# A change to a kernel

A Trainium2 kernel in Tile. Each change is traced through the code before it is run; then its result is given, and at the end why.

## The inputs

From the reference program:

~~~python
D_MODEL = 1024
BATCH = 1
SEQ = 1024
DEPTH = 1
N_HEADS = 8
N_KV_HEADS = 2
HEAD_DIM = 64
ATTN_WIDTH = N_HEADS * HEAD_DIM
CONV_CH = D_MODEL - ATTN_WIDTH
N_IDX_HEADS = 8
IDX_DIM = 64
TOPK_MAX = 256
CONV_K = 31
D_FF = 4 * D_MODEL
ROPE_THETA = 500000.0
Q_BLOCK = 128
EPS = 1e-6
SPLITS = (ATTN_WIDTH, N_KV_HEADS * HEAD_DIM, N_KV_HEADS * HEAD_DIM,
          N_IDX_HEADS * IDX_DIM, IDX_DIM, N_IDX_HEADS, 2 * CONV_CH)
D_IN = ATTN_WIDTH + 4 * N_KV_HEADS * HEAD_DIM // 2 + N_IDX_HEADS * IDX_DIM + IDX_DIM + N_IDX_HEADS + 2 * CONV_CH
kernel_name = "hybrid_dsa_conformer_adaln_layer"
_drawn_inputs = setup_inputs
def setup_inputs(seed: int = 0) -> dict:
    key = jax.random.key(seed)
    ks = jax.random.split(key, 20)
    f32 = jnp.float32
    nrm = lambda k, shp, s: jax.random.normal(k, shp, f32) * s
    x = jax.random.normal(ks[0], (BATCH, SEQ, D_MODEL), f32)
    c = jax.random.normal(ks[1], (BATCH, D_MODEL), f32)
    offset = jax.random.randint(ks[2], (BATCH, 1), 0, 1024, dtype=jnp.int32)
    positions = offset + jnp.arange(SEQ, dtype=jnp.int32)[None, :]
    return {
        "x": x,
        "c": c,
        "positions": positions,
        "w_ada": nrm(ks[3], (DEPTH, D_MODEL, 6 * D_MODEL), 0.5 * D_MODEL ** -0.5),
        "b_ada": nrm(ks[4], (DEPTH, 6 * D_MODEL), 0.01),
        "g_mix": 1.0 + nrm(ks[5], (DEPTH, D_MODEL), 0.02),
        "w_in": nrm(ks[6], (DEPTH, D_MODEL, D_IN), D_MODEL ** -0.5),
        "conv_w": nrm(ks[7], (DEPTH, CONV_K, CONV_CH), CONV_K ** -0.5),
        "conv_b": nrm(ks[8], (DEPTH, CONV_CH), 0.01),
        "conv_norm_g": 1.0 + nrm(ks[9], (DEPTH, CONV_CH), 0.02),
        "conv_norm_b": nrm(ks[10], (DEPTH, CONV_CH), 0.01),
        "w_out": nrm(ks[11], (DEPTH, D_MODEL, D_MODEL), D_MODEL ** -0.5),
        "g_mlp": 1.0 + nrm(ks[12], (DEPTH, D_MODEL), 0.02),
        "w_up": nrm(ks[13], (DEPTH, D_MODEL, D_FF), D_MODEL ** -0.5),
        "w_down": nrm(ks[14], (DEPTH, D_FF, D_MODEL), D_FF ** -0.5),
        "g_final": 1.0 + nrm(ks[15], (D_MODEL,), 0.02),
    }
def setup_inputs(seed=0):
    import zlib
    import numpy as np
    out = dict(_drawn_inputs(seed))
    spreads = {}
    factors = {'b_ada': 3.574,
     'g_mix': 8.0,
     'conv_b': 53.506,
     'conv_norm_g': 108.381,
     'conv_norm_b': 200.0,
     'g_mlp': 17.474,
     'g_final': 21.138}
    for name, (base, spread) in spreads.items():
        noise = np.random.default_rng([zlib.crc32(name.encode()), seed]).standard_normal(out[name].shape)
        drawn = base * np.exp(spread * noise) if base else spread * noise
        out[name] = __import__('jax').numpy.asarray(drawn.astype(out[name].dtype))
    for name, factor in factors.items():
        out[name] = (out[name] * factor).astype(out[name].dtype)
    return out
~~~

## The kernel

This version passes the check below. Parts that the changes do not touch are left out, as marked.

~~~python
from contextlib import ExitStack
from fractions import Fraction
import concourse.bass as bass
import concourse.tile as tile
from concourse import mybir
from concourse._compat import with_exitstack
from concourse.masks import make_identity
FT = mybir.dt.float32
FR = mybir.dt.float32r
BF = mybir.dt.bfloat16
I32 = mybir.dt.int32
U8 = mybir.dt.uint8
AF = mybir.ActivationFunctionType
OP = mybir.AluOpType
S = 1024
D = 1024
KD = D // 128
NB = S // 128
NH = 8
# ... lines 20 to 25 left out
NEG = -3.0e38
EXCL = -1.0e30
# ... lines 28 to 33 left out
C2 = _part(TWO_PI - C1, 21)
C3 = _part(TWO_PI - C1 - C2, 33)
C4 = TWO_PI - C1 - C2 - C3
INV_FREQ = [500000.0 ** (-j / 8.0) for j in range(8)]
@with_exitstack
def layer(ctx, tc, x, c, positions, w_ada, b_ada, g_mix, w_in, conv_w, conv_b,
          conv_norm_g, conv_norm_b, w_out, g_mlp, w_up, w_down, g_final, out, dump=None):
    nc = tc.nc
    V, A, P, T, SP = nc.vector, nc.scalar, nc.gpsimd, nc.tensor, nc.sync
    x, positions = x[0], positions[0]
    w_ada, w_in, conv_w, w_out, w_up, w_down = (a[0] for a in (w_ada, w_in, conv_w, w_out, w_up, w_down))
    out = out[0]
    def dbg(name, ap):
        if dump and name in dump:
            SP.dma_start(dump[name], ap)
    const = ctx.enter_context(tc.tile_pool(name="const", bufs=1))
    wpool = ctx.enter_context(tc.tile_pool(name="wpool", bufs=1))
# ... lines 51 to 58 stand in the diff
        return big.tile([128, 8, 512], FR, name="half", bufs=4)
    def bcast_row(src, off, n):
        return bass.AP(tensor=src.tensor, offset=src.offset + off, ap=[[0, 128], [1, n]])
    def mm3(ps, ah, al, bh, bl, first, last):
        T.matmul(ps, ah, bh, start=first, stop=False)
        T.matmul(ps, ah, bl, start=False, stop=False)
        T.matmul(ps, al, bh, start=False, stop=last)
# ... lines 66 to 73 stand in the diff
        v = raw[:, :nch * cols].rearrange("p (k n) -> p k n", k=nch)
        o = 0
        for s, n in srcs:
            SP.dma_start(v[:, :, o:o + n], s)
            o += n
# ... lines 79 to 88 stand in the diff
    cwT = const.tile([128, 4, CK], FT, name="cwT")
# ... lines 90 to 96 stand in the diff
                    fill=EXCL, base=0, channel_multiplier=1)
    half_c = const.tile([128, 8], FT, name="half_c")
    P.memset(half_c, -0.5)
    cond = const.tile([128, 8], FT, name="cond")
    condb, bada, gmix, gmlp = vT[:, 0:8], vT[:, 8:56], vT[:, 56:64], vT[:, 64:72]
    convb, cng, cnb = vT[:, 72:76], vT[:, 76:80], vT[:, 80:84]
    def rsqrt(dst, ms, tmp, n):
        P.tensor_tensor(dst, ms, half_c[:, :n], op=OP.pow)
        V.tensor_tensor(tmp, ms, dst, op=OP.mult)
# ... lines 106 to 128 stand in the diff
        A.activation(cond, condb, AF.Silu)
        posf = st.tile([8, 128], FT, name="posf")
        V.tensor_copy(posf, posi)
        tq = tp_tile()
        T.transpose(tq[:, 0, :8], posf, ident[:8, :8])
        posT = st.tile([128, 8], FT, name="posT")
        V.tensor_copy(posT, tq[:, 0, :8])
        ang = st.tile([128, NB, 8], FT, name="ang")
        for j in range(8):
            V.tensor_scalar(ang[:, :, j], posT, INV_FREQ[j], None, op0=OP.mult)
        m, mh, ml, rr = (st.tile([128, NB, 8], FT, name=n) for n in ("m", "mh", "ml", "rr"))
        def rint(dst, src, k):
            V.tensor_scalar(dst, src, k, MAGIC, op0=OP.mult, op1=OP.add)
            V.tensor_scalar(dst, dst, MAGIC, None, op0=OP.subtract)
        def take(n, k):
            V.scalar_tensor_tensor(rr, n, -float(k), rr, op0=OP.mult, op1=OP.add)
        rint(m, ang, float(1 / (TWO_PI * 2048)))
        rint(mh, m, 1.0 / 512)
        V.tensor_scalar(mh, mh, 512.0, None, op0=OP.mult)
# ... lines 148 to 154 left out
        take(m, C1)
        take(m, C2)
        take(mh, 2048 * C3)
        take(ml, 2048 * C3)
        take(m, C3 + C4)
        take(mh, 2048 * C4)
        take(ml, 2048 * C4)
        V.tensor_scalar(rr, rr, 3.1415925, -3.1415925, op0=OP.min, op1=OP.max)
        A.activation(sn[:, :, 0:8], rr, AF.Sin)
        A.activation(ml, rr, AF.Abs)
        V.tensor_scalar(ml, ml, -1.0, 1.5707963267948966, op0=OP.mult, op1=OP.add)
        A.activation(cs[:, :, 0:8], ml, AF.Sin)
        V.tensor_copy(sn[:, :, 8:16], sn[:, :, 0:8])
        V.tensor_copy(cs[:, :, 8:16], cs[:, :, 0:8])
        tw = tp_tile()
        for j in range(4):
            T.transpose(tw[:, j, :CK], cwr[:, j * 128:(j + 1) * 128], ident[:CK, :CK])
# ... lines 172 to 178 stand in the diff
            col = slice(g0, g0 + 4)
            V.tensor_scalar(ms[:, col], ms[:, col], 1.0 / D, EPS, op0=OP.mult, op1=OP.add)
            rsqrt(rs[:, col], ms[:, col], tmp1[:, col], 4)
        for b in range(NB):
            V.tensor_scalar(xs[b], xs[b], rs[:, b:b + 1], None, op0=OP.mult)
            for q in range(2):
                t = tp_tile()
                for j in range(4):
                    k = 4 * q + j
                    T.transpose(t[:, j, :], xs[b][:, k * 128:(k + 1) * 128], ident)
# ... lines 189 to 199 stand in the diff
        V.scalar_tensor_tensor(a1, a1, 1.0, gmix, op0=OP.add, op1=OP.mult)
        for hf in range(2):
            hT[hf] = (half_tile(), half_tile())
        for k in range(KD):
            xk = xT[:, k, :]
            V.tensor_scalar(xk, xk, a1[:, k:k + 1], sh1[:, k:k + 1], op0=OP.mult, op1=OP.add)
            for hf in range(2):
                hi, lo = hT[hf]
                A.activation(hi[:, k, :], xk[:, hf * 512:(hf + 1) * 512], AF.Copy)
                (V if (k + hf) % 2 == 0 else P).tensor_tensor(
                    lo[:, k, :], xk[:, hf * 512:(hf + 1) * 512], hi[:, k, :].bitcast(FT), op=OP.subtract)
        for k in range(KD):
            dbg("hT", xT[:, k, :]) if k == 0 else None
    def hblk(b, k, s):
        return hT[b // 4][s][:, k, (b % 4) * 128:(b % 4 + 1) * 128]
    att = ctx.enter_context(ExitStack())
    at = att.enter_context(tc.tile_pool(name="att", bufs=1, reuse_waits="tile"))
    def win(c0, n, k0, nk):
        return w_in[k0 * 128:(k0 + nk) * 128, c0:c0 + n].rearrange("(k p) n -> p k n", p=128)
    kk = [at.tile([128, 4, 192], FT, name="kk", tag="glu", bufs=2) for _ in range(2)]
    vv = at.tile([128, NB, 128], FT, name="vv")
    wi = at.tile([128, NB, 8], FT, name="wi", bufs=1)
    pieces = []
# ... lines 223 to 237 stand in the diff
        cb = cs[:, b0:b0 + nb, :] if nb > 1 else cs[:, b0, None, :].to_broadcast([128, heads, 16])
        sb = sn[:, b0:b0 + nb, :] if nb > 1 else sn[:, b0, None, :].to_broadcast([128, heads, 16])
        V.tensor_tensor(ta, n16, cb, op=OP.mult)
        V.tensor_tensor(tb_, n16, sb, op=OP.mult)
        V.tensor_tensor(n16[:, :, 0:8], ta[:, :, 0:8], tb_[:, :, 8:16], op=OP.subtract)
        V.tensor_tensor(n16[:, :, 8:16], ta[:, :, 8:16], tb_[:, :, 0:8], op=OP.add)
    def rtmp(n):
        return (at.tile([128, 8, 16], FT, name="ra", bufs=1)[:, :n, :],
                at.tile([128, 8, 16], FT, name="rb", bufs=1)[:, :n, :])
    def stack_keys(col, tag):
        hi, lo = (at.tile([128, S], FR, name="keys", tag=tag, bufs=4) for _ in range(2))
        for g0 in (0, 4):
            kt = kk[g0 // 4]
            rope(kt[:, :, col:col + 16], g0, 4, 1, *rtmp(4))
            src = kt[:, :, None, col:col + 64].to_broadcast([128, 4, 2, 64])
            nh = at.tile([128, 4, 2, 64], FR, name="nh", tag="pt", bufs=4)
            nl = at.tile([128, 4, 2, 64], FR, name="nl", tag="pt", bufs=4)
            V.tensor_copy(nh, src)
            V.tensor_tensor(nl, src, nh.bitcast(FT), op=OP.subtract)
            for n, dst in ((nh, hi), (nl, lo)):
                t = tp_tile(FR)
                for i in range(4):
                    T.transpose(t[:, i, :], n[:, i, :, :], identr)
                A.copy(dst[:, g0 * 128:(g0 + 4) * 128], t.bitcast(FT).rearrange("p a b -> p (a b)"))
        return hi, lo
    kih, kil = stack_keys(128, "y")
    ks = [stack_keys(64 * g, "ks") for g in range(2)]
    def split_heads(src, nh):
        qs = at.tile([128, 8, 2, 64], FR, name="qs", bufs=1)
        v = src.rearrange("p (h d) -> p h d", d=64)
        A.activation(qs[:, :nh, 0, :], v, AF.Copy)
        V.tensor_tensor(qs[:, :nh, 1, :], v, qs[:, :nh, 0, :].bitcast(FT), op=OP.subtract)
        qT = []
        for h0 in range(0, nh, 4):
            t = tp_tile(FR)
            for i in range(4):
                T.transpose(t[:, i, :], qs[:, h0 + i, :, :], identr)
            qq = at.tile([128, 4, 128], FR, name="qT", bufs=3)
            (A.copy if h0 == 0 else V.tensor_copy)(qq, t.bitcast(FT))
            qT += [qq[:, i, :] for i in range(4)]
        return qT
    def spans(n):
        return [(0, n)] if n <= 512 else [(0, n // 2), (n // 2, n // 2)]
# ... lines 281 to 317 stand in the diff
        for k0 in (0, 4):
            h, l = load_w([(win(1352 + 128 * j, 128, k0, 4), 128), (win(1864 + 128 * j, 128, k0, 4), 128)], 4, 256)
            w += [(h[:, i, :], l[:, i, :]) for i in range(4)]
        gl = at.tile([128, CK - 1 + S], FT, name="glu", bufs=2)
        glus[j] = gl
        P.memset(gl[:, 0:CK - 1], 0.0)
        for hf in range(2):
            ph, pl = hT[hf]
            pa, pg = mm_tile(), mm_tile()
            for o, p in ((128, pg), (0, pa)):
# ... lines 328 to 334 stand in the diff
        y = at.tile([128, S], FT, name="y", tag="y", bufs=4)
        ych[j] = y
        gl = glus[j]
        V.tensor_scalar(y, gl[:, 0:S], cwT[:, j, 0:1], convb[:, j:j + 1], op0=OP.mult, op1=OP.add)
        for tap in range(1, CK):
            V.scalar_tensor_tensor(y, gl[:, tap:tap + S], cwT[:, j, tap:tap + 1], y, op0=OP.mult, op1=OP.add)
        dbg(f"y{j}", y)
# ... lines 342 to 358 stand in the diff
            T.matmul(ps, ones, acc[:, s * 512:(s + 1) * 512], start=True, stop=True)
            V.tensor_tensor(dst[:, s * 512:(s + 1) * 512], ps, dst[:, s * 512:(s + 1) * 512], op=OP.add)
    def ada_col(part, dst):
        acc = ada_part(part)
        ps = mm_tile(8)
        for k in range(KD):
            T.matmul(ps[:, k:k + 1], acc[:, k * 128:(k + 1) * 128], ones[:, 0:1], start=True, stop=True)
        V.tensor_tensor(dst, ps, bada[:, part * 8:part * 8 + 8], op=OP.add)
    bias = {0: caus[:, 128:256], 1: caus}
    bits = const.tile([128, 8], I32, name="bits")
    flag = const.tile([128, 8], I32, name="flag")
# ... lines 370 to 382 stand in the diff
        V.tensor_scalar(bits[:, cols], flag[:, cols], -(1 << 30), None, op0=OP.bitwise_xor)
        for bit in range(30, -1, -1):
            for b in bs:
                L = (b + 1) * 128
                col = slice(b, b + 1)
                sj = at.tile([128, S], U8, name="sj", bufs=1)[:, :L]
                A.activation(sj, score[b], AF.Sign, bias=bits[:, col].bitcast(FT), accum_out=cnt[:, col])
                V.tensor_scalar(flag[:, col], cnt[:, col], float(2 * TOPK - 1 - L), float(1 << bit),
# ... lines 391 to 396 stand in the diff
            thr = thrs[:, col]
            V.tensor_scalar(thr, bits[:, col].bitcast(FT), -1.0, None, op0=OP.mult)
            count(b, thr, OP.is_gt, cnt)
            V.tensor_scalar(cnt[:, col], cnt[:, col], float(TOPK), 5.9604652e-08, op0=OP.is_ge, op1=OP.mult)
            V.tensor_scalar(thr2[:, col], thr, -1.0, None, op0=OP.mult)
            V.tensor_tensor(thr2[:, col], thr2[:, col], thr, op=OP.max)
            V.scalar_tensor_tensor(thr, thr2[:, col], cnt[:, col], thr, op0=OP.mult, op1=OP.add)
            count(b, thr, OP.is_gt, cnt)
            V.tensor_scalar(cnt[:, col], cnt[:, col], -1.0, float(TOPK), op0=OP.mult, op1=OP.add)
            e = at.tile([128, S], BF, name="e", tag="pt", bufs=4)[:, :L]
            r = at.tile([128, S], FT, name="r", tag="qs", bufs=1)[:, :L]
            V.tensor_scalar(e, score[b], thr, None, op0=OP.is_equal)
            V.tensor_tensor_scan(r, e, e, 0.0, op0=OP.add, op1=OP.bypass)
            V.scalar_tensor_tensor(e, r, cnt[:, col], e, op0=OP.is_gt, op1=OP.mult)
            V.scalar_tensor_tensor(e, score[b], thr, e, op0=OP.is_lt, op1=OP.add)
# ... lines 412 to 425 stand in the diff
            kh, kl = ks[h // 4]
            sb = at.tile([128, S], FT, name="sb", bufs=3)[:, :L]
# ... lines 428 to 434 stand in the diff
                                       op1=OP.max, accum_out=mx[:, i:i + 1])
            if len(sp) == 2:
                V.tensor_tensor(mx[:, 0:1], mx[:, 0:1], mx[:, 1:2], op=OP.max)
            V.tensor_scalar(mx[:, 2:3], mx[:, 0:1], -0.125, None, op0=OP.mult)
            A.activation(sb, sb, AF.Exp, bias=mx[:, 2:3], scale=0.125, accum_out=rsum[:, h:h + 1])
            for i0 in range(0, b + 1, 4):
                ni = min(4, b + 1 - i0)
                t = tp_tile()
                for i in range(ni):
                    T.transpose(t[:, i, :], sb[:, (i0 + i) * 128:(i0 + i + 1) * 128], ident)
                pt = at.tile([128, 4, 128], FT, name="pt", tag="pt", bufs=4)
                A.copy(pt[:, :ni, :], t[:, :ni, :])
                for i in range(ni):
                    T.matmul(po[:, h * 64:(h + 1) * 64], pt[:, i, :],
                             vv[:, i0 + i, 64 * (h // 4):64 * (h // 4) + 64],
                             start=(i0 + i == 0), stop=(i0 + i == b))
        rinv = at.tile([128, 8], FT, name="rinv", bufs=2)
        V.reciprocal(rinv, rsum)
        o = at.tile([128, 512], FT, name="o", tag="qn", bufs=2)
        V.tensor_tensor(o.rearrange("p (h d) -> p h d", d=64), po.rearrange("p (h d) -> p h d", d=64),
                        rinv[:, :, None].to_broadcast([128, 8, 64]), op=OP.mult)
        dbg(f"o{b}", o)
        t = tp_tile()
        for i in range(4):
            T.transpose(t[:, i, :], o[:, i * 128:(i + 1) * 128], ident)
        put(mix[b // 4], slice(0, 4), b, t)
    def put(pair, ks_, b, t):
        hi, lo = pair
        cols = slice((b % 4) * 128, (b % 4 + 1) * 128)
        A.copy(hi[:, ks_, cols], t)
        V.tensor_tensor(lo[:, ks_, cols], t, hi[:, ks_, cols].bitcast(FT), op=OP.subtract)
    def conv_norm(b):
        t = tp_tile()
        for j in range(4):
            T.transpose(t[:, j, :], ych[j][:, b * 128:(b + 1) * 128], ident)
        st6 = at.tile([128, 6], FT, name="st6", bufs=2)
        mv = at.tile([128, 4], FT, name="mv", bufs=2)
        V.bn_stats(st6, t.rearrange("p a b -> p (a b)"))
        V.bn_aggr(mv[:, 0:2], st6)
        V.tensor_scalar(mv[:, 1:2], mv[:, 1:2], EPS, None, op0=OP.add)
        rsqrt(mv[:, 2:3], mv[:, 1:2], mv[:, 3:4], 1)
        yn = at.tile([128, 4, 128], FT, name="yn", tag="qn", bufs=2)
        V.tensor_scalar(yn, t, mv[:, 0:1], mv[:, 2:3], op0=OP.subtract, op1=OP.mult)
        t = tp_tile()
        ys = at.tile([128, 4, 128], FT, name="ys", tag="pt", bufs=4)
        for j in range(4):
# ... lines 481 to 524 stand in the diff
        mh_, ml_ = mix[hf]
        x2 = {}
        for b in range(4):
            x2[b] = at.tile([128, D], FT, name="x2", tag="y", bufs=4)
            SP.dma_start(x2[b], x[(4 * hf + b) * 128:(4 * hf + b + 1) * 128, :])
        for n0 in range(4):
            w = []
            for k0 in (0, 4):
                h, l = load_w([(w_out[k0 * 128:(k0 + 4) * 128, n0 * 256:(n0 + 1) * 256]
                                .rearrange("(k p) n -> p k n", p=128), 256)], 4, 256)
                w += [(h[:, i, :], l[:, i, :]) for i in range(4)]
            cols = slice(n0 * 256, (n0 + 1) * 256)
            for b in range(4):
                ps = mm_tile(256)
                for k in range(KD):
                    mm3(ps, mh_[:, k, b * 128:(b + 1) * 128], ml_[:, k, b * 128:(b + 1) * 128], *w[k],
                        k == 0, k == KD - 1)
                tm = at.tile([128, 256], FT, name="tm2", tag="pt", bufs=4)
                V.tensor_tensor(tm, ps, gt1[:, cols], op=OP.mult)
                V.tensor_tensor(x2[b][:, cols], x2[b][:, cols], tm, op=OP.add)
        h2T[hf] = (half_tile(), half_tile())
        for b in range(4):
            bb = 4 * hf + b
            SP.dma_start(x2_d[bb * 128:(bb + 1) * 128, :], x2[b])
            dbg(f"x2{bb}", x2[b])
            jk = at.tile([128, S], U8, name="sj", bufs=1)
            q4 = at.tile([128, 4], FT, name="q4", bufs=2)
            A.activation(jk, x2[b], AF.Square, accum_out=q4[:, 0:1])
            V.tensor_scalar(q4[:, 1:2], q4[:, 0:1], 1.0 / D, EPS, op0=OP.mult, op1=OP.add)
            rsqrt(q4[:, 2:3], q4[:, 1:2], q4[:, 3:4], 1)
            V.tensor_scalar(x2[b], x2[b], q4[:, 2:3], None, op0=OP.mult)
            for q in range(2):
                t = tp_tile()
                hr = at.tile([128, 4, 128], FT, name="hr", tag="pt", bufs=4)
                for j in range(4):
                    k = 4 * q + j
                    T.transpose(t[:, j, :], x2[b][:, k * 128:(k + 1) * 128], ident)
# ... lines 562 to 578 stand in the diff
        w = []
        for k0 in (0, 4):
            h, l = load_w([(w_up[k0 * 128:(k0 + 4) * 128, f0:f0 + 256].rearrange("(k p) n -> p k n", p=128), 256)],
                          4, 256)
            w += [(h[:, i, :], l[:, i, :]) for i in range(4)]
        uh, ul, wd = {}, {}, {}
        for fc in range(2):
            uh[fc] = ml_.tile([128, S], FR, name="uh", bufs=3)
# ... lines 587 to 598 stand in the diff
                A.copy(uh[fc][:, cols], rl)
                V.tensor_tensor(ul[fc][:, cols], rl, uh[fc][:, cols].bitcast(FT), op=OP.subtract)
# ... lines 601 to 606 stand in the diff
                cols = slice(s * 512, (s + 1) * 512)
                for fc in range(2):
                    r = slice(b * 128, (b + 1) * 128)
                    mm3(ps, uh[fc][:, r], ul[fc][:, r], wd[fc][0][:, cols], wd[fc][1][:, cols], fc == 0, fc == 1)
                if fg == 0:
                    A.copy(acc[b][:, cols], ps)
                else:
                    V.tensor_tensor(acc[b][:, cols], ps, acc[b][:, cols], op=OP.add)
            if fg == NG - 1:
                xr = ml_.tile([128, D], FT, name="xr", bufs=2)
                SP.dma_start(xr, x2_d[b * 128:(b + 1) * 128, :])
                V.tensor_tensor(acc[b], acc[b], gt2, op=OP.mult)
                V.tensor_tensor(acc[b], acc[b], xr, op=OP.add)
                q4 = ml_.tile([128, 4], FT, name="q4", bufs=2)
                A.activation(xr, acc[b], AF.Square, accum_out=q4[:, 0:1])
                V.tensor_scalar(q4[:, 1:2], q4[:, 0:1], 1.0 / D, EPS, op0=OP.mult, op1=OP.add)
                rsqrt(q4[:, 2:3], q4[:, 1:2], q4[:, 3:4], 1)
                V.scalar_tensor_tensor(acc[b], acc[b], q4[:, 2:3], gfin, op0=OP.mult, op1=OP.mult)
                SP.dma_start(out[b * 128:(b + 1) * 128, :], acc[b])
_INS = ["x", "c", "positions", "w_ada", "b_ada", "g_mix", "w_in", "conv_w", "conv_b", "conv_norm_g",
        "conv_norm_b", "w_out", "g_mlp", "w_up", "w_down", "g_final"]
def kernel(**inputs):
# ... lines 629 to 637 left out
    args.append(nc.dram_tensor("out_0_dram", (1, S, D), FT, kind="ExternalOutput").ap())
# ... lines 639 to 642 left out
~~~

## The check

Each version is built for the chip and then run in the instruction-level simulator with its race detector on. The run must end, and the outputs must be finite and agree with the reference within bounds. A version can fail by a data race, a semaphore race, a deadlock, NaN or inf, wrong values, a read of memory that it has not written, or a refusal by the build. The simulator fills memory that was never written with NaN and refuses most reads of bytes that still belong to an earlier tile. Tile gives a tile its slot at its first write; tiles of one tag take their slots in the order in which the code first writes them, while other ready work may be reordered; a deadlock over slots is found when the kernel is built. The race detector takes semaphore waits and drains, with what follows from them, as order. Queue order serves between TensorE's matmuls and transposes, except in the row-tile case below; on another engine it does not order a compute instruction's write after an earlier compute instruction's read, whatever the distance. It also counts as data races, when nothing orders them, two engines on one PSUM bank and 32-partition quadrant, reads included; two matmuls from different row tiles of one tiling mode into one bank and quadrant; and two Pool instructions in which different Q7 cores both read or both write the same 16 partitions, the cores being counted from each operand's start partition. A wait on an engine's compute instruction covers its earlier compute instructions. Most reads of SBUF or PSUM bytes last written under another tensor's name are refused, padding included.

## Change 1, to the kernel above

~~~diff
--- before.py
+++ after.py
@@ -51,8 +51,10 @@
     big = ctx.enter_context(tc.tile_pool(name="big", bufs=1))
     dram = ctx.enter_context(tc.tile_pool(name="dram", bufs=1, space=bass.MemoryType.DRAM))
     psum = ctx.enter_context(tc.tile_pool(name="psum", bufs=1, space=bass.MemoryType.PSUM))
-    def mm_tile(n=512, dt=FT):
-        return psum.tile([128, n], dt, name="mm", bufs=5)
+    def mm_tile(n=512):
+        return psum.tile([128, n], FT, name="mm", bufs=3)
+    def mc_tile(n=512):
+        return psum.tile([128, n], FT, name="mc", bufs=2)
     def tp_tile(dt=FT):
         return psum.tile([128, 4, 128], dt, name="tp", bufs=2)
     def half_tile():
@@ -66,8 +68,9 @@
     def split_w(raw, n, lo_engine=None):
         hi = wpool.tile([128, 1024], FR, name="whi", bufs=4)
         lo = wpool.tile([128, 1024], FR, name="wlo", bufs=4)
-        A.activation(hi[:, :n], raw[:, :n], AF.Copy)
-        (lo_engine or P).tensor_tensor(lo[:, :n], raw[:, :n], hi[:, :n].bitcast(FT), op=OP.subtract)
+        with tc.high_priority(offset=3000):
+            A.activation(hi[:, :n], raw[:, :n], AF.Copy)
+            (lo_engine or P).tensor_tensor(lo[:, :n], raw[:, :n], hi[:, :n].bitcast(FT), op=OP.subtract)
         return hi, lo
     def load_w(srcs, nch, cols, lo_engine=None):
         raw = wpool.tile([128, 1024], FT, name="wraw", bufs=2)
@@ -79,10 +82,8 @@
         hi, lo = split_w(raw, nch * cols, lo_engine)
         return (hi[:, :nch * cols].rearrange("p (k n) -> p k n", k=nch),
                 lo[:, :nch * cols].rearrange("p (k n) -> p k n", k=nch))
-    ident = const.tile([128, 128], FT, name="ident")
-    make_identity(nc, ident)
     identr = const.tile([128, 128], FR, name="identr")
-    V.tensor_copy(identr, ident)
+    ident = identr.bitcast(FT)
     ones = const.tile([128, 128], FT, name="ones")
     P.memset(ones, 1.0)
     vT = const.tile([128, 84], FT, name="vT")
@@ -90,7 +91,6 @@
     cs = const.tile([128, NB, 16], FT, name="cs")
     sn = const.tile([128, NB, 16], FT, name="sn")
     modT = const.tile([128, 32], FT, name="modT")
-    gt1 = const.tile([128, D], FT, name="gt1", tag="row", bufs=1)
     caus = const.tile([128, 256], BF, name="caus")
     P.memset(caus, 0.0)
     P.affine_select(caus[:, 128:256], caus[:, 128:256], pattern=[[-1, 128]], compare_op=OP.is_ge,
@@ -106,23 +106,27 @@
         V.tensor_tensor(tmp, tmp, dst, op=OP.mult)
         V.tensor_scalar(tmp, tmp, -0.5, 1.5, op0=OP.mult, op1=OP.add)
         V.tensor_tensor(dst, dst, tmp, op=OP.mult)
+    q_d = dram.tile([S, 512], FT, name="q_d")
+    qi_d = dram.tile([S, 512], FT, name="qi_d")
+    x2_d = dram.tile([S, D], FT, name="x2_d")
     hT = {}
     with tc.tile_pool(name="start", bufs=1, reuse_waits="tile") as st:
+        idf = st.tile([128, 128], FT, name="idf")
+        make_identity(nc, idf)
+        V.tensor_copy(identr, idf)
         rows = st.tile([84, 128], FT, name="rows")
         cwr = st.tile([CK, CCH], FT, name="cwr")
         posi = st.tile([8, 128], I32, name="posi")
-        xs = [st.tile([128, D], FT, name="xs", bufs=4) for _ in range(NB)]
+        xs = [st.tile([128, D], FT, name="xs", bufs=8) for _ in range(NB)]
         SP.dma_start(rows[0:8], c.rearrange("o (k p) -> (o k) p", p=128))
         SP.dma_start(posi, positions.rearrange("(k p) -> k p", p=128))
-        for b in range(4):
+        for b in range(NB):
             SP.dma_start(xs[b], x[b * 128:(b + 1) * 128, :])
         r0 = 8
         for a, n in ((b_ada, 48), (g_mix, 8), (g_mlp, 8), (conv_b, 4), (conv_norm_g, 4), (conv_norm_b, 4)):
             A.dma_start(rows[r0:r0 + n], a.rearrange("o (k p) -> (o k) p", p=128))
             r0 += n
         A.dma_start(cwr, conv_w)
-        for b in range(4, NB):
-            SP.dma_start(xs[b], x[b * 128:(b + 1) * 128, :])
         tv = tp_tile()
         T.transpose(tv[:, 0, :84], rows, ident[:84, :84])
         V.tensor_copy(vT, tv[:, 0, :84])
@@ -172,7 +176,7 @@
         V.tensor_copy(cwT, tw[:, :, :CK])
         xT = st.tile([128, KD, S], FT, name="xT")
         ms, rs, tmp1 = (st.tile([128, 8], FT, name=n) for n in ("ms", "rs", "tmp1"))
-        junk = st.tile([128, D], BF, name="junk")
+        junk = st.tile([128, D], U8, name="junk")
         for b in range(NB):
             A.activation(junk, xs[b], AF.Square, accum_out=ms[:, b:b + 1])
         for g0 in (0, 4):
@@ -189,11 +193,13 @@
                 (V.tensor_copy if q else A.copy)(xT[:, 4 * q:4 * q + 4, b * 128:(b + 1) * 128], t)
         pa = mm_tile()
         for k in range(KD):
-            wa = st.tile([128, 2 * D], FT, name="wa", bufs=4)
-            A.dma_start(wa, w_ada[k * 128:(k + 1) * 128, 0:2 * D])
-            for j in range(16):
-                T.matmul(pa[:, j:j + 1], wa[:, j * 128:(j + 1) * 128], cond[:, k:k + 1],
-                         start=(k == 0 and j == 0), stop=(k == KD - 1 and j == 15), skip_group_check=True)
+            for part in range(2):
+                wa = st.tile([128, D], FT, name="wa", bufs=6)
+                SP.dma_start(wa, w_ada[k * 128:(k + 1) * 128, part * D:(part + 1) * D])
+                for i in range(8):
+                    j = 8 * part + i
+                    T.matmul(pa[:, j:j + 1], wa[:, i * 128:(i + 1) * 128], cond[:, k:k + 1],
+                             start=(k == 0 and j == 0), stop=(k == KD - 1 and j == 15), skip_group_check=True)
         V.tensor_tensor(modT[:, 0:16], pa[:, 0:16], bada[:, 0:16], op=OP.add)
         sh1 = modT[:, 0:8]
         a1 = modT[:, 8:16]
@@ -223,15 +229,16 @@
     for k0, nk in ((0, 3), (3, 3), (6, 2)):
         h, l = load_w([(win(512, 256, k0, nk), 256), (win(1280, 72, k0, nk), 72)], nk, 328, V if k0 < 6 else P)
         pieces += [(h[:, i, :], l[:, i, :]) for i in range(nk)]
-    for g0 in (0, 4):
-        ps = [mm_tile(328) for _ in range(4)]
+    for g0, gn in ((0, 3), (3, 3), (6, 2)):
+        ps = [mm_tile(328) for _ in range(gn)]
         for k in range(KD):
-            for i in range(4):
+            for i in range(gn):
                 mm3(ps[i], hblk(g0 + i, k, 0), hblk(g0 + i, k, 1), *pieces[k], k == 0, k == KD - 1)
-        for i in range(4):
-            A.copy(kk[g0 // 4][:, i, 0:128], ps[i][:, 0:128])
+        for i in range(gn):
+            kt = kk[(g0 + i) // 4][:, (g0 + i) % 4, :]
+            A.copy(kt[:, 0:128], ps[i][:, 0:128])
             V.tensor_copy(vv[:, g0 + i, :], ps[i][:, 128:256])
-            A.copy(kk[g0 // 4][:, i, 128:192], ps[i][:, 256:320])
+            A.copy(kt[:, 128:192], ps[i][:, 256:320])
             V.tensor_scalar(wi[:, g0 + i, :], ps[i][:, 320:328], float(NH ** -0.5), None, op0=OP.mult)
     def rope(v3, b0, nb, heads, ta, tb_):
         n16 = v3
@@ -281,37 +288,41 @@
     order = [7, 6, 5, 4, 3, 2]
     score = {b: at.tile([128, S], FT, name="sb", bufs=3)[:, :(b + 1) * 128] if b > 5 else
              at.tile([128, (b + 1) * 128], FT, name=f"score{b}") for b in order}
-    for g in range(2):
-        w = []
-        for k0 in (0, 4):
-            h, l = load_w([(win(768 + 256 * g, 256, k0, 4), 256)], 4, 256)
-            w += [(h[:, i, :], l[:, i, :]) for i in range(4)]
-        for b in order:
-            ps = mm_tile(256)
-            for k in range(KD):
-                mm3(ps, hblk(b, k, 0), hblk(b, k, 1), *w[k], k == 0, k == KD - 1)
-            qn = at.tile([128, 512], FT, name="qn", bufs=2)[:, :256]
-            A.copy(qn, ps)
-            rope(qn.rearrange("p (h d) -> p h d", d=64)[:, :, 0:16], b, 1, 4, *rtmp(4))
-            qT = split_heads(qn, 4)
-            for i in range(4):
-                wcol = wi[:, b, 4 * g + i:4 * g + i + 1]
-                for s0, n in spans((b + 1) * 128):
-                    ps = mm_tile(n)
-                    T.matmul(ps, qT[i], kih[:, s0:s0 + n], start=True, stop=False)
-                    T.matmul(ps, qT[i], kil[:, s0:s0 + n], start=False, stop=True)
-                    rl = at.tile([128, 512], FT, name="rl", tag="pt", bufs=4)[:, :n]
-                    A.activation(rl, ps, AF.Relu, scale=0.125)
-                    sc = score[b][:, s0:s0 + n]
-                    if g == 0 and i == 0:
-                        V.tensor_scalar(sc, rl, wcol, None, op0=OP.mult)
-                    else:
-                        V.scalar_tensor_tensor(sc, rl, wcol, sc, op0=OP.mult, op1=OP.add)
-            if g == 1:
-                d = score[b][:, b * 128:(b + 1) * 128]
-                P.affine_select(d, d, pattern=[[-1, 128]], compare_op=OP.is_ge, fill=NEG, base=0,
-                                channel_multiplier=1)
-                dbg(f"score{b}", score[b])
+    def proj_heads(c0, blocks, dst):
+        for g in range(2):
+            w = []
+            for k0 in (0, 4):
+                h, l = load_w([(win(c0 + 256 * g, 256, k0, 4), 256)], 4, 256)
+                w += [(h[:, i, :], l[:, i, :]) for i in range(4)]
+            for b in blocks:
+                ps = mm_tile(256)
+                for k in range(KD):
+                    mm3(ps, hblk(b, k, 0), hblk(b, k, 1), *w[k], k == 0, k == KD - 1)
+                qe = at.tile([128, 512], FT, name="qe", tag="fe", bufs=2)[:, :256]
+                A.copy(qe, ps)
+                rope(qe.rearrange("p (h d) -> p h d", d=64)[:, :, 0:16], b, 1, 4, *rtmp(4))
+                SP.dma_start(dst[b * 128:(b + 1) * 128, 256 * g:256 * g + 256], qe)
+    def load_heads(src, b):
+        qn = at.tile([128, 512], FT, name="qn", bufs=2)
+        SP.dma_start(qn, src[b * 128:(b + 1) * 128, :])
+        return split_heads(qn, 8)
+    def index_scores(b):
+        qT = load_heads(qi_d, b)
+        for h in range(NH):
+            for s0, n in spans((b + 1) * 128):
+                ps = mc_tile(n)
+                T.matmul(ps, qT[h], kih[:, s0:s0 + n], start=True, stop=False)
+                T.matmul(ps, qT[h], kil[:, s0:s0 + n], start=False, stop=True)
+                rl = at.tile([128, 512], FT, name="rl", tag="pt", bufs=4)[:, :n]
+                A.activation(rl, ps, AF.Relu, scale=0.125)
+                sc = score[b][:, s0:s0 + n]
+                if h == 0:
+                    V.tensor_scalar(sc, rl, wi[:, b, h:h + 1], None, op0=OP.mult)
+                else:
+                    V.scalar_tensor_tensor(sc, rl, wi[:, b, h:h + 1], sc, op0=OP.mult, op1=OP.add)
+        d = score[b][:, b * 128:(b + 1) * 128]
+        P.affine_select(d, d, pattern=[[-1, 128]], compare_op=OP.is_ge, fill=NEG, base=0, channel_multiplier=1)
+        dbg(f"score{b}", score[b])
     ych, glus = {}, {}
     def glu_chunk(j):
         w = []
@@ -328,7 +339,7 @@
                 for k in range(KD):
                     h, l = w[k]
                     mm3(p, h[:, o:o + 128], l[:, o:o + 128], ph[:, k, :], pl[:, k, :], k == 0, k == KD - 1)
-            sg = at.tile([128, 512], FT, name="sg", tag="pt", bufs=4)
+            sg = at.tile([128, 512], FT, name="sg", tag="fe", bufs=2)
             A.activation(sg, pg, AF.Sigmoid)
             V.tensor_tensor(gl[:, CK - 1 + hf * 512:CK - 1 + (hf + 1) * 512], pa, sg, op=OP.mult)
     def conv_chunk(j):
@@ -342,17 +353,14 @@
     def ada_part(part):
         acc = at.tile([128, D], FT, name="acc", tag="y", bufs=4)
         for k in range(KD):
-            wa = wpool.tile([128, D], FT, name="wraw", bufs=2)
+            wa = acc if k == 0 else at.tile([128, D], FT, name="wa", tag="y" if k % 2 else "sb",
+                                            bufs=4 if k % 2 else 3)
             SP.dma_start(wa, w_ada[k * 128:(k + 1) * 128, part * D:(part + 1) * D])
-            if k == 0:
-                P.tensor_scalar(acc, wa, cond[:, 0:1], None, op0=OP.mult)
-            else:
-                tm = at.tile([128, D], FT, name="tm", tag="y", bufs=4)
-                P.tensor_scalar(tm, wa, cond[:, k:k + 1], None, op0=OP.mult)
-                P.tensor_tensor(acc, acc, tm, op=OP.add)
+            P.tensor_scalar(wa, wa, cond[:, k:k + 1], None, op0=OP.mult)
+            if k:
+                P.tensor_tensor(acc, acc, wa, op=OP.add)
         return acc
-    def ada_row(part, dst, pool, tag):
-        acc = ada_part(part)
+    def ada_row(part, dst, acc):
         SP.dma_start(dst, bcast_row(b_ada, part * D, D))
         for s in range(2):
             ps = mm_tile()
@@ -370,13 +378,13 @@
     cnt = const.tile([128, 8], FT, name="cnt")
     thrs = const.tile([128, 8], FT, name="thrs")
     thr2 = const.tile([128, 8], FT, name="thr2")
-    def topk(bs):
+    def count(b, thr, op, dst):
+        jk = at.tile([128, S], U8, name="jk", bufs=1)[:, :(b + 1) * 128]
+        V.tensor_scalar(jk, score[b], thr, 0.0, op0=op, op1=OP.add, accum_out=dst[:, b:b + 1])
+    def search(bs):
         n = len(bs)
         c0 = bs[-1]
         cols = slice(c0, c0 + n)
-        def count(b, thr, op, dst):
-            jk = at.tile([128, S], U8, name="jk", bufs=1)[:, :(b + 1) * 128]
-            V.tensor_scalar(jk, score[b], thr, 0.0, op0=op, op1=OP.add, accum_out=dst[:, b:b + 1])
         for b in bs:
             count(b, 0.0, OP.is_ge, cnt)
         V.tensor_scalar(flag[:, cols], cnt[:, cols], float(TOPK), -1.0, op0=OP.is_lt, op1=OP.mult)
@@ -391,6 +399,7 @@
                                 op0=OP.is_lt, op1=OP.mult)
                 V.scalar_tensor_tensor(bits[:, col], bits[:, col], (1 << (bit - 1)) if bit else 0, flag[:, col],
                                        op0=OP.bitwise_xor, op1=OP.bitwise_xor)
+    def select(bs):
         for b in bs:
             L = (b + 1) * 128
             col = slice(b, b + 1)
@@ -412,14 +421,10 @@
             bt = at.tile([128, L], BF, name=f"bias{b}") if b > 5 else score[b].bitcast(BF)[:, :L]
             V.tensor_scalar(bt, e, EXCL, None, op0=OP.mult)
             bias[b] = bt
-    q_d = dram.tile([S, 512], FT, name="q_d")
-    x2_d = dram.tile([S, D], FT, name="x2_d")
     mix = {}
     def attention(b):
         L = (b + 1) * 128
-        qn = at.tile([128, 512], FT, name="qn", bufs=2)
-        SP.dma_start(qn, q_d[b * 128:(b + 1) * 128, :])
-        qT = split_heads(qn, 8)
+        qT = load_heads(q_d, b)
         po = psum.tile([128, 512], FT, name="po")
         rsum = at.tile([128, 8], FT, name="rsum", bufs=2)
         for h in range(NH):
@@ -428,7 +433,7 @@
             mx = at.tile([128, 4], FT, name="mx", bufs=4)
             sp = spans(L)
             for i, (s0, n) in enumerate(sp):
-                ps = mm_tile(n)
+                ps = mc_tile(n)
                 T.matmul(ps, qT[h], kh[:, s0:s0 + n], start=True, stop=False)
                 T.matmul(ps, qT[h], kl[:, s0:s0 + n], start=False, stop=True)
                 V.tensor_tensor_reduce(sb[:, s0:s0 + n], ps, bias[b][:, s0:s0 + n], 1.0, NEG, op0=OP.add,
@@ -481,44 +486,37 @@
             T.transpose(t[:, j, :], yn[:, j, :], ident)
             A.activation(ys[:, j, :], t[:, j, :], AF.Silu, bias=cnb[:, j:j + 1], scale=cng[:, j:j + 1])
         put(mix[b // 4], slice(4, 8), b, ys)
-    def q_proj():
-        for g in range(2):
-            w = []
-            for k0 in (0, 4):
-                h, l = load_w([(win(256 * g, 256, k0, 4), 256)], 4, 256)
-                w += [(h[:, i, :], l[:, i, :]) for i in range(4)]
-            for b in range(NB):
-                ps = mm_tile(256)
-                for k in range(KD):
-                    mm3(ps, hblk(b, k, 0), hblk(b, k, 1), *w[k], k == 0, k == KD - 1)
-                qn = at.tile([128, 512], FT, name="qn", bufs=2)[:, :256]
-                A.copy(qn, ps)
-                rope(qn.rearrange("p (h d) -> p h d", d=64)[:, :, 0:16], b, 1, 4, *rtmp(4))
-                SP.dma_start(q_d[b * 128:(b + 1) * 128, 256 * g:256 * g + 256], qn)
+    sh2, a2 = modT[:, 16:24], modT[:, 24:32]
+    proj_heads(768, order, qi_d)
+    for b in order:
+        index_scores(b)
     glu_chunk(0)
+    search([7, 6])
+    acc_g = ada_part(2)
+    ada_col(3, sh2)
+    ada_col(4, a2)
+    V.scalar_tensor_tensor(a2, a2, 1.0, gmlp, op0=OP.add, op1=OP.mult)
+    conv_chunk(0)
     glu_chunk(1)
-    q_proj()
-    topk([7, 6])
-    conv_chunk(0)
     conv_chunk(1)
     glu_chunk(2)
     glu_chunk(3)
-    topk([5, 4])
-    topk([3, 2])
-    ada_row(2, gt1, const, "row")
-    ada_col(3, modT[:, 16:24])
-    ada_col(4, modT[:, 24:32])
-    sh2, a2 = modT[:, 16:24], modT[:, 24:32]
-    V.scalar_tensor_tensor(a2, a2, 1.0, gmlp, op0=OP.add, op1=OP.mult)
+    proj_heads(0, [7, 6, 5, 4, 3, 2, 1, 0], q_d)
+    select([7, 6])
+    search([5, 4])
+    mix[1] = (half_tile(), half_tile())
+    attention(7)
+    attention(6)
+    select([5, 4])
+    search([3, 2])
+    attention(5)
+    attention(4)
     conv_chunk(2)
     conv_chunk(3)
-    mix[1] = (half_tile(), half_tile())
-    for b in (7, 6, 5, 4):
-        attention(b)
-    for b in (7, 6, 5, 4):
-        conv_norm(b)
+    gt1 = at.tile([128, D], FT, name="gt1", tag="glu", bufs=2)
+    ada_row(2, gt1, acc_g)
     mix[0] = (half_tile(), half_tile())
-    for b in (3, 2, 1, 0):
+    for b in (7, 6, 5, 4, 3, 2, 1, 0):
         conv_norm(b)
     h2T = {}
     def out_proj(hf):
@@ -562,17 +560,27 @@
                     A.activation(hr[:, j, :], t[:, j, :], AF.Identity, bias=sh2[:, k:k + 1],
                                  scale=a2[:, k:k + 1])
                 put(h2T[hf], slice(4 * q, 4 * q + 4), bb, hr)
+    select([3, 2])
     out_proj(1)
     for b in (3, 2, 1, 0):
         attention(b)
     out_proj(0)
-    gt2 = const.tile([128, D], FT, name="gt2", tag="row", bufs=1)
-    ada_row(5, gt2, const, "row")
     att.close()
     ml_ = ctx.enter_context(tc.tile_pool(name="mlp", bufs=1, reuse_waits="tile"))
     gfin = ml_.tile([128, D], FT, name="gfin")
     SP.dma_start(gfin, bcast_row(g_final, 0, D))
     acc = {b: ml_.tile([128, D], FT, name=f"acc{b}") for b in range(NB)}
+    gt2 = ml_.tile([128, D], FT, name="gt2")
+    def gate2():
+        acc2 = ml_.tile([128, D], FT, name="g2acc")
+        for k in range(KD):
+            wa = ml_.tile([128, D], FT, name="wa", tag="xr", bufs=2)
+            SP.dma_start(wa, w_ada[k * 128:(k + 1) * 128, 5 * D:6 * D])
+            if k:
+                V.scalar_tensor_tensor(acc2, wa, cond[:, k:k + 1], acc2, op0=OP.mult, op1=OP.add)
+            else:
+                V.tensor_scalar(acc2, wa, cond[:, 0:1], None, op0=OP.mult)
+        ada_row(5, gt2, acc2)
     NG = F_FF // 256
     for fg in range(NG):
         f0 = fg * 256
@@ -587,12 +595,12 @@
             ul[fc] = ml_.tile([128, S], FR, name="ul", bufs=3)
             for hf in (1, 0):
                 hh, hl = h2T[hf]
-                ps = mm_tile()
+                ps = mc_tile()
                 for k in range(KD):
                     wh, wl = w[k]
                     mm3(ps, wh[:, fc * 128:(fc + 1) * 128], wl[:, fc * 128:(fc + 1) * 128], hh[:, k, :], hl[:, k, :],
                         k == 0, k == KD - 1)
-                rl = ml_.tile([128, 512], FT, name="rl", bufs=3)
+                rl = ml_.tile([128, 512], FT, name="rl", bufs=2)
                 A.activation(rl, ps, AF.Relu)
                 V.tensor_tensor(rl, rl, rl, op=OP.mult)
                 cols = slice(hf * 512, (hf + 1) * 512)
@@ -601,6 +609,8 @@
         for fc in range(2):
             h, l = load_w([(w_down[f0 + fc * 128:f0 + (fc + 1) * 128, None, :], 1024)], 1, 1024)
             wd[fc] = (h[:, 0, :], l[:, 0, :])
+        if fg == 3:
+            gate2()
         for b in (4, 5, 6, 7, 0, 1, 2, 3):
             for s in range(2):
                 ps = mm_tile()
~~~

### Trace

1. The diff, in order.
 - PSUM: tag `mm` goes from 5 to 3 bufs, and new tag `mc` has 2.
 - `split_w` goes under `tc.high_priority`.
 - `ident` becomes `identr.bitcast(FT)`, filled from start tile `idf`.
 - `gt1` leaves const. The DRAM tiles are declared earlier, and `qi_d` is new.
 - `xs` has 8 bufs, `junk` is U8, and `wa` is halved to [128, 1024] with 6 bufs.
 - The K/V projection runs in groups of 3, 3, 2.
 - `proj_heads`, `load_heads` and `index_scores` replace the fused index loop and `q_proj`; new tag `fe` holds `qe` and `sg`.
 - `ada_part` multiplies in place, with tiles under tags `y` and `sb`.
 - `topk` splits into `search` and `select`.
 - The main sequence is reordered: `acc_g` lives long, and `gt1` sits under tag `glu`.
 - `gt2` and `gate2` go to the mlp pool, up-projections use `mc`, and `rl` has 2 bufs.

2. PSUM. The new sum is `mm` 3 + `mc` 2 + `tp` 2 + `po` 1 = 8 banks; the Trainium skill's PSUM page gives 8 banks of 2 KiB per partition. The K/V loop holds `ps` for `gn` tiles, at most 3, the size of the ring. Blocks run 0-2, 3-5, 6-7. Block 3 goes to `kk[0][:, 3]`, block 4 to `kk[1][:, 0]`, block 7 to `kk[1][:, 3]`: all eight slots are filled before `stack_keys`. `glu_chunk` holds two `mm` tiles. No caller shown passes a dtype to `mm_tile`.

3. Identity. Is `ident` read before it is written? `make_identity(nc, idf)` then `V.tensor_copy(identr, idf)` precede the first transpose, `T.transpose(tv[:, 0, :84], rows, ident[:84, :84])`. Zero and one are exact in FR, and the bitcast names the same tile. Slicing a bitcast already occurs in `score[b].bitcast(BF)[:, :L]`. Closed.

4. Start-phase space, in bytes.
 - const: 3776 (identr, ones, cs, sn, caus, cwT 512 each; vT 352; modT 128; seven 32-byte tiles 224, totalling 3776).
 - wpool: 16384 + 16384 + 8192 = 40960. big: 65536.
 - start: idf, rows, posi, posf 2048; cwr 2048; xs 32768; xT 32768; wa 24576; junk 1024; angles 1280; posT and three statistics 128. Sum 96640.

 The total is 206912, against the about 208 KiB usable on the SBUF page. Lines 148 to 154 are not shown; about 5,900 bytes remain.

5. att space.
 - glu 8448, vv 4096, wi 256, ra and rb 1024, y 16384, ks 16384, pt 8192.
 - qs 4096, qT 6144, sb 12288, scores 5..2 9216.
 - qn 4096, fe 4096, sj and jk 2048, bias7 and bias6 3840, small tiles 448.

 The sum is 101056; with 3776 + 40960 + 65536 that makes 211328, about 1,500 below the limit. The old version had 4096 less in att but 4608 more in const, so the total falls by 512. The mlp pool adds gt2 and g2acc and drops one `rl`: about 82 KB, below att. Everything fits.

6. The `wa` halves and `pa`. `start` is set only at k=0, j=0, the first matmul in code order. It clears the bank's bits, so j=1..15 at k=0 overwrite and k=1..7 accumulate. Part 1 computes j = 8 + i, with columns `i*128` of its own tile. Both halves come through SP in code order, and Tile keeps same-bank TensorE instructions in queue order. The values match the old loop.

7. Heads through DRAM. For b in 7..2, `proj_heads(768, order, qi_d)` writes columns 0..255 (g=0) and 256..511 (g=1) of the rows that `load_heads(qi_d, b)` reads; rows of blocks 0 and 1 are never read. `proj_heads(0, ...)` covers all eight blocks before `attention(7)`. `split_heads(qn, 8)` fills two `qT` tiles of three; the next block's second waits for the previous block's first to be released, and that block's matmuls depend on nothing later. Head h uses `wi[:, b, h]`, as 4*g+i did.

8. `ada_part`. At k=0 `wa` is `acc`, loaded and scaled in place. Odd k take tag `y`, even k from 2 take tag `sb`. With `score[7]` and `score[6]` in two `sb` slots, the third rotates through k=2, 4, 6. With `kih`, `kil` and `acc` in `y`, the fourth rotates through k=1, 3, 5, 7. Each `wa` ends at its add into `acc`. All operands are SBUF at partition 0 on Pool, so each core meets only its own 16 partitions.

9. Does `acc_g` deadlock tag `y`? It is held from `ada_part(2)` to `ada_row(2, gt1, acc_g)`. At `conv_chunk(2)` the slots are acc_g, ych0, ych1, ych2: four. `conv_chunk(3)` needs a fifth, and ych0..2 end only in `conv_norm`, so ych3 must wait for acc_g. Its last readers are `T.matmul(ps, ones, acc[...])`, two of them, on TensorE. They need `ones`, acc_g and two `mm` slots, whose earlier holders do not depend on ych3. The following add needs `gt1`, whose `glu` slot comes from `glus[2]`, finished in `conv_chunk(2)`. Neither matmul depends on ych3 or any later `y` tile. They are ready work of another tag and may be scheduled ahead of the stalled Vector write. A possible early start of `conv_norm` takes `tp` slots, which `ada_row` does not use. There is a wait here but no cycle.

10. The other rings.
 - `glu`: kk0, kk1 end in `stack_keys`; chunk 2 follows `conv_chunk(0)`, chunk 3 follows `conv_chunk(1)`.
 - `half`: hT's four tiles end after `proj_heads(0)` and `glu_chunk(3)`; mix[1] and mix[0] take the four, and `h2T[1]` follows mix[1]'s matmuls.
 - `x2` takes `y` after every `conv_norm`.
 - The attention `sb` follows `select([7, 6])`, which frees both scores.

11. `search` and `select`. The per-block columns of `cnt`, `bits`, `thrs` are disjoint between pairs, and each `select` follows its `search`. `count` takes no pair variable. Biases exist before use: 7, 6; then 5, 4; 3, 2 before the last attentions; 0, 1 from `caus`. U8 `junk` affects only a discarded output; the sum goes to FT `ms`.

12. `gate2` and the rest. acc2 is first written at k=0 by `tensor_scalar`. `gt2` gets the broadcast bias, then the add, at fg 3; it is first read at `NG - 1`. `gt1` is complete before `out_proj(1)`, and its pool closes after `out_proj(0)`. `tc.high_priority` changes order only, since dependencies and tag order remain.

13. The riskiest new access is ych3's first write while acc_g holds a `y` slot; the two `T.matmul(ps, ones, acc...)` lines free it independently. The next is the margin of about 1,500 bytes, which is wider than before. No fault was found, so a pass is forecast, with some doubt over the slot wait.

Verdict before the run: it passes the check (chance of passing: 81 in 100).

### Result

The version passed the check.

## Why change 1 passed

A near version deadlocked:

~~~text
DeadlockException: Deadlock detected!
Tile wa_8461 (needed by I-8462, InstDMACopy from kernel.py::578) is waiting for a slot of tag 'xr' of pool 'mlp' (bufs=2); all of that tag's slots are held by wa_8455, wa_8458.
Tile acc2_8454 (needed by I-8457, InstTensorScalarPtr from kernel.py::582) is waiting for a slot of tag 'acc2' (without tag= or offset=, a tile's tag is its name) of pool 'mlp' (bufs=1); all of that tag's slots are held by acc2_7471.
Tile uh_8688 (needed by I-8718, InstTensorCopy from kernel.py::607) is waiting for a slot of tag 'uh' (without tag= or offset=, a tile's tag is its name) of pool 'mlp' (bufs=3); all of that tag's slots are held by uh_8318, uh_8380, uh_8626.
[cut]
~~~

From that version to this one:

~~~diff
--- before.py
+++ after.py
@@ -573,5 +573,5 @@
     gt2 = ml_.tile([128, D], FT, name="gt2")
     def gate2():
-        acc2 = ml_.tile([128, D], FT, name="acc2")
+        acc2 = ml_.tile([128, D], FT, name="g2acc")
         for k in range(KD):
             wa = ml_.tile([128, D], FT, name="wa", tag="xr", bufs=2)
~~~

The place that could most easily have broken is the accumulator of `gate2`, in the `mlp` pool. The rule comes from the near version's message: without `tag=` or `offset=`, a tile's tag is its name. The pool already holds `acc = {b: ml_.tile([128, D], FT, name=f"acc{b}") for b in range(NB)}`, whose b = 2 tile is named `acc2` and has one slot.

The near version named the gate's accumulator `acc2` as well. The message says `acc2_8454` waits while `acc2_7471` holds the only slot; `acc2_7471` is most likely `acc[2]`, since only those two tiles bear that name. `acc[2]` is written from the first `fg` on and held until its store to `out` at `fg == NG - 1`, which follows `V.tensor_tensor(acc[b], acc[b], gt2, op=OP.mult)`. That multiply needs `gt2`, and `ada_row(5, gt2, acc2)` needs the gate's accumulator: a cycle. The `xr` and `uh` waits are likely its consequences: two `wa` tiles stay held because their first reader writes the blocked accumulator.

The passing version differs in one line, `acc2 = ml_.tile([128, D], FT, name="g2acc")`, a tag of its own. The Python variable is still `acc2`, which does not matter. The build and the simulator run passed; nothing here ran on a chip.

The trace in hindsight. The numbers recount: 206912 and 211328 bytes, margins of about 5,900 and 1,500, and eight PSUM banks.

Step 9 weighed most in the forecast; the build settles its doubt, since `acc_g` leaves tag `y` without a cycle. The margin of step 5 is settled too.

Step 12 checked the first write of `gate2`'s accumulator but not whether its tag was already taken by `acc{b}`, and step 13 ranked other risks first. The real risk was thus passed over, though the line that closes it is printed.

Step 12's words on `tc.high_priority`, that "dependencies and tag order remain", rest for the tag order on the rule stated under the check; that the call changes priority alone is a guess about the builder, and the pass agrees with it here. Step 4 named its left-out lines, 148 to 154.

To carry over. When a change adds a tile without `tag=` to a pool, compare its `name=` string, not its variable, with every tag in that pool, each `tag=` and the name of each tile without one, f-string names expanded, and ask whether the present holder is released before the new tile's first write.
